# A change to a kernel

A Trainium2 kernel in raw Bass. Each change is traced through the code before it is run; then its result is given, and at the end why.

## The inputs

From the reference program:

~~~python
D_MODEL = 1024
BATCH = 1
SEQ = 1024
DEPTH = 1
D_MIX = D_MODEL
D_POOL = D_MIX // 2
POOL_WINDOWS = (2, 4, 8, 16)
N_POOL_GROUPS = len(POOL_WINDOWS)
POOL_GROUP = D_POOL // N_POOL_GROUPS
HEAD_DIM = 64
D_ATTN = D_MIX - D_POOL
N_HEADS = D_ATTN // HEAD_DIM
N_KV_HEADS = 2
GQA_GROUP = N_HEADS // N_KV_HEADS
D_KV = N_KV_HEADS * HEAD_DIM
WINDOW = 128
BLOCK = 128
IN_WIDTHS = (D_POOL, D_POOL, D_ATTN, D_KV, D_KV, D_ATTN)
D_IN = sum(IN_WIDTHS)
EPS = 1e-6
NEG_INF = -1e30
CHUNK = 64
Q_BLOCK = 128
H_FOX = 8
H_CHK = 8
W_FOX = H_FOX * HEAD_DIM
W_CHK = H_CHK * HEAD_DIM
LEFT_CHUNKS = 8
MAX_REL = 128
N_REL = 2 * MAX_REL + 1
N_BRANCH = 2
D_FF = 4 * D_MODEL
NEG = -1e30
N_IN = 3 * W_FOX + H_FOX + 3 * W_CHK + N_BRANCH * D_MODEL
SPLITS = tuple(np.cumsum([W_FOX, W_FOX, W_FOX, H_FOX, W_CHK, W_CHK, W_CHK]).tolist())
_drawn_inputs = setup_inputs
def setup_inputs(seed=0):
    out = dict(first_inputs(seed))
    for name, value in second_inputs(seed + 1).items():
        if name != "x":
            out[name + "_2"] = value
    return out
def setup_inputs(seed=0):
    import zlib
    import numpy as np
    out = dict(_drawn_inputs(seed))
    spreads = {}
    factors = {'attn_sinks': 5.432,
     'norm1_2': 8.0,
     'rel_bias_2': 3.264,
     'norm2_2': 3.597,
     'final_norm_2': 2.673}
    for name, (base, spread) in spreads.items():
        noise = np.random.default_rng([zlib.crc32(name.encode()), seed]).standard_normal(out[name].shape)
        drawn = base * np.exp(spread * noise) if base else spread * noise
        out[name] = __import__('jax').numpy.asarray(drawn.astype(out[name].dtype))
    for name, factor in factors.items():
        out[name] = (out[name] * factor).astype(out[name].dtype)
    return out
~~~

## The kernel

This version passes the check below. Parts that the changes do not touch are left out, as marked.

~~~python
from contextlib import ExitStack
import concourse.bass as bass
from concourse import mybir
ALU = mybir.AluOpType
ACT = mybir.ActivationFunctionType
F32 = mybir.dt.float32
F32R = mybir.dt.float32r
BF16 = mybir.dt.bfloat16
P = 128
S = 1024
D = 1024
NB = S // P
KT = D // P
HALF = 512
HD = 64
NH = 8
EPS = 1e-6
BIG = 1e30
BAND = 5 * P
REL = BAND + P - 1
POOL_WINDOWS = (2, 4, 8, 16)
PAD = 16
G_POOL = 0
G_K1, G_V1 = 8, 9
G_SWA = 10
G_OUT1 = 18
G_FORGET = 26
G_HEADS2 = 27
G_GATES2 = 51
G_OUT2 = 75
G_MLP = 83
G_END = 147
C_POOL, C_PGATE, C_Q, C_K, C_V, C_AGATE = 0, 512, 1024, 1536, 1664, 1792
C_QA, C_KA, C_VA, C_F, C_QC, C_KC, C_VC, C_GA, C_GB = 0, 512, 1024, 1536, 1544, 2056, 2568, 3080, 4104
CONST_LOADS = 10
CONSTS_MADE = 14
SWA, CHK, FOX = 0, 1, 2
KEY_BLOCKS = {SWA: 2, FOX: 8, CHK: 5}
PAIRS = 4
TWO, THREE, TAIL, NONE = range(4)
FILL = {TWO: (1, 1, 1, 1, 1, 0, 1, 1, 1, 1, 1, 1, 0, 1, 1, 1, 1, 1),
        THREE: (2, 2, 2, 2, 1, 1, 1, 1, 1, 1, 1, 1, 1, 1, 1, 1, 2, 2),
        TAIL: (0, 0, 0, 1, 0, 1, 0, 1, 0, 1, 0, 1, 0, 1, 0, 1, 0, 0),
        NONE: (0,) * 18}
def chunk_ends(kind):
    ends, total = [], 0
    for n, steps in enumerate(FILL[kind]):
        total += steps
        if steps and total % KT == 0:
            ends.append(n)
    return ends
ENDS = {k: chunk_ends(k) for k in FILL}
Y_PAIR = (2, 0, 1, 3)
K_PARTS = [(0, 0), (0, 1), (1, 0), (1, 1)]
def fill_of(r):
    return TWO if r in (0, 2 * PAIRS - 1) else THREE
def keys_of(kind, qb):
    n = min(qb + 1, KEY_BLOCKS[kind])
    return qb + 1 - n, n
def units_of(kind):
    out, first = [], 0
    for qb in range(NB):
        for hh in range(2):
            k0, n = keys_of(kind, qb)
            groups = [(k0 + a, min(4, n - a)) for a in range(0, n, 4)]
            out.append((qb, hh, groups, first))
            first += len(groups)
    return out, first
def score_parts(nk):
    if nk == 1:
        return [2 * P]
    if nk == 5:
        return [3 * P, 2 * P]
    return [min(4, nk - a) * P for a in range(0, nk, 4)]
def score_at(nk):
    parts = score_parts(nk)
    return HALF - parts[0] if len(parts) == 2 else 0
UNITS = {k: units_of(k)[0] for k in (SWA, FOX, CHK)}
GROUPS = {k: units_of(k)[1] for k in (SWA, FOX, CHK)}
GROUP0 = {SWA: 0, CHK: PAIRS * GROUPS[SWA], FOX: PAIRS * (GROUPS[SWA] + GROUPS[CHK])}
class Count:
    def __init__(self, eng, sem):
        self.eng, self.sem, self.at, self.n = eng, sem, 0, 0
    def done(self, ins):
        ins.then_inc(self.sem, 1)
        self.n += 1
    def wait(self):
        self.eng.wait_ge(self.sem, self.at + self.n)
    def loop(self, times, per, body):
        start = self.at + self.n
        with self.eng.Fori(0, times) as i:
            self.at, self.n = start + i * per, 0
            body(i)
            assert self.n == per, (self.n, per)
        self.at, self.n = start + times * per, 0
def build(nc, x, w_in, pool_w, pool_scale, attn_sinks, w_out, norm_pre, norm_post, norm1_2, w_in_2,
          forget_bias_2, rel_tail, w_branch_a_2, w_branch_b_2, w_out_2, norm2_2, w_up_2, w_down_2,
          final_norm_2, out):
    c_rows = nc.dram_tensor("c_rows", (NH, S), F32, kind="Internal").ap()
    rel_rows = nc.dram_tensor("rel_rows", (NH, 768), F32, kind="Internal").ap()
    rel_copies = nc.dram_tensor("rel_copies", (NH, P * REL), F32, kind="Internal").ap()
    x1_store = nc.dram_tensor("x1_store", (P, KT, S), F32, kind="Internal").ap()
    base = (nc.sbuf_base + 31) // 32 * 32
    KB = 1024
    used = {"top": base}
    def place(name, shape, dtype, offset):
        return nc.alloc_sbuf_tensor_at(name, shape, dtype, offset=offset)
    def keep(name, shape, dtype):
        size = 4 if dtype in (F32, F32R) else 2
        for n in shape[1:]:
            size *= n
        t = place(name, shape, dtype, used["top"])
        used["top"] += (size + 31) // 32 * 32
        return t
# ... lines 115 to 125 left out
    causal_b = keep("causal_b", [P, P], BF16)
    gains = keep("gains", [P, 5, KT], F32)
    pscale = keep("pscale", [P, 4], F32)
    sinks = keep("sinks", [P, NH], F32)
    slopes = keep("slopes", [P, NH], F32)
    pair_c = keep("pair_c", [P, 2, 4], F32)
    o_seq = keep("o_seq", [P, 2, P], F32)
    counts = keep("counts", [P, 4, PAD], F32)
    fbias = keep("fbias", [NH, 1], F32)
    least = keep("least", [P, 2], F32)
    total = keep("total", [P, 4], F32)
    sink_p = keep("sink_p", [P, 4], F32)
    inv_total = keep("inv_total", [P, 2], F32)
    eps_col = keep("eps_col", [P, 1], F32)
    X0 = used["top"]
    X = place("X", [P, KT, S], F32, X0)
    O0 = X0 + 32 * KB
    O = place("O", [P, KT, S], F32, O0)
    T0 = O0 + 32 * KB
    def t_at(name, shape, dtype, kib):
        return place(name, shape, dtype, T0 + kib * KB)
# ... lines 147 to 154 left out
    s_gate = t_at("s_gate", [P, S], F32, 23)
    poolw = t_at("poolw", [P, 4, P], F32, 27)
    fix = t_at("fix", [P, PAD], F32, 29)
    tmp = t_at("tmp", [P, S], F32, 0)
    q_st = [t_at("q_st0", [P, 2, S], F32R, 4), place("q_st1", [P, 2, S], F32R, X0)]
    k_hi = [t_at("k_hi0", [P, 2, S], F32R, 12), place("k_hi1", [P, 2, S], F32R, X0 + 8 * KB)]
    k_lo = [t_at("k_lo0", [P, 2, S], F32R, 20), place("k_lo1", [P, 2, S], F32R, X0 + 16 * KB)]
    v_seq = [t_at("v_seq0", [P, NB, P], F32, 28), place("v_seq1", [P, NB, P], F32, X0 + 24 * KB)]
    probs = t_at("probs", [P, 2, S], F32, 32)
    probs_t = t_at("probs_t", [P, 4, 4 * P], F32, 40)
    bias_fox = [[t_at("bias_fox00", [P, S], F32, 48), place("bias_fox01", [P, S], F32, O0 + 12 * KB)],
                [t_at("bias_fox10", [P, S], F32, 52), t_at("bias_fox11", [P, S], F32, 56)]]
    bias_chk = [t_at("bias_chk0", [P, 2, BAND], F32, 48), t_at("bias_chk1", [P, 2, BAND], F32, 53)]
    q_swa1 = t_at("q_swa1", [P, 2, S], F32R, 34)
    probs_swa = t_at("probs_swa", [P, 2, 2 * P], F32, 32)
    probs_t_swa = t_at("probs_t_swa", [P, 4, 2 * P], F32, 42)
    bias_swa = [t_at("bias_swa0", [P, 2, 2 * P], F32, 46), t_at("bias_swa1", [P, 2, 2 * P], F32, 48)]
    z_swa = t_at("z_swa", [P, S], F32, 50)
    dist = t_at("dist", [P, 256], F32, 58)
    outside = t_at("outside", [P, 256], F32, 59)
    BUF = {SWA: dict(q=[q_st[0], q_swa1], kh=[k_hi[0]] * 2, kl=[k_lo[0]] * 2, v=[v_seq[0]] * 2,
                     probs=probs_swa, probs_t=probs_t_swa, bias=bias_swa),
           FOX: dict(q=q_st, kh=k_hi, kl=k_lo, v=v_seq, probs=probs, probs_t=probs_t, bias=bias_fox),
           CHK: dict(q=q_st, kh=k_hi, kl=k_lo, v=v_seq, probs=probs, probs_t=probs_t, bias=bias_chk)}
    addend = t_at("addend", [P, 2, S], F32, 32)
    f_z, f_e, f_w, f_l = (place(f"f_{n}", [NH, S], F32, O0 + 4 * i * KB) for i, n in enumerate("zewl"))
    rel_in = t_at("rel_in", [NH, 257], F32, 51)
    rel_ext = t_at("rel_ext", [NH, 768], F32, 53)
    o_hi = place("o_hi", [P, KT, S], F32R, X0)
    o_lo = place("o_lo", [P, KT, S], F32R, O0)
    g_z = t_at("g_z", [P, 2, S], F32, 4)
    merge = t_at("merge", [P, KT, S], F32, 12)
    g_m = t_at("g_m", [P, 2, S], F32, 44)
    relu = t_at("relu", [P, 2, S], F32, 32)
    hid = t_at("hid", [P, 2, S], F32, 40)
    u_hi = t_at("u_hi", [P, KT, S], F32R, 0)
    u_lo = place("u_lo", [P, KT, S], F32R, O0)
    y_out = t_at("y_out", [P, 4, D], F32, 0)
    x_in = place("x_in", [P, NB, D], F32, O0)
    def f32(ap):
        return ap.bitcast(F32)
    with ExitStack() as ctx:
        ps = ctx.enter_context(nc.psum_tensor("ps", [P, 8, HALF], F32))
        def pair(n):
            return ps[:, 2 * n:2 * n + 2, :].rearrange("p b n -> p (b n)")
        def bank(n, cols=HALF):
            return ps[:, n, 0:cols]
        def sem(name):
            return ctx.enter_context(nc.semaphore(name))
        x_loaded = [sem(f"x_loaded{i}") for i in range(NB)]
        consts_loaded = sem("consts_loaded")
        raw_loaded = [sem("raw_loaded0"), sem("raw_loaded1")]
        consts_made = sem("consts_made")
        pool_made = sem("pool_made")
        hi_made = sem("hi_made")
        weights_split = sem("weights_split")
        halves_done = sem("halves_done")
        pairs_free = sem("pairs_free")
        own = sem("dve_own")
        x_turned = sem("x_turned")
        x_copied = sem("x_copied")
        operand_hi = sem("operand_hi")
        operand_ready = sem("operand_ready")
        squared = sem("squared")
        summed = sem("summed")
        mean_done = sem("mean_done")
        root_made = sem("root_made")
        diag_made = sem("diag_made")
        spread_done = sem("spread_done")
        rstd_ready = sem("rstd_ready")
        pooled_ready = sem("pooled_ready")
        mixed = sem("mixed")
        pair_consts = sem("pair_consts")
        bias_masked = sem("bias_masked")
        act_steps = sem("act_steps")
# ... lines 230 to 239 left out
        turned = sem("turned")
        turned_copied = sem("turned_copied")
        pv_done = sem("pv_done")
        o_scaled = sem("o_scaled")
# ... lines 244 to 268 left out
        block = ctx.enter_context(nc.Block())
        w_in_v = w_in.rearrange("(k p) n -> p k n", p=P)
        w_in2_v = w_in_2.rearrange("(k p) n -> p k n", p=P)
        w_out_v = w_out.rearrange("(k p) n -> p k n", p=P)
        w_out2_v = w_out_2.rearrange("(k p) n -> p k n", p=P)
        wa_v = w_branch_a_2.rearrange("(k p) n -> p k n", p=P)
        wb_v = w_branch_b_2.rearrange("(k p) n -> p k n", p=P)
        up_v = w_up_2.rearrange("(k p) n -> p k n", p=P)
        down_v = w_down_2.rearrange("(c k p) n -> c p k n", k=KT, p=P)
        @block.sync
        def _(sp):
            def load(before, slot, src):
                if before is not None:
                    sp.wait_ge(weights_split, before - 1)
                    sp.sem_inc(slots_begun)
                sp.dma_start(raw[:, slot], src).then_inc(raw_loaded[slot], 16)
            def chunk(g, w, col, w_second=None, first=False):
                if not isinstance(col, int):
                    col = sp.snap(col)
                for half in range(2):
                    if w_second is None:
                        src = w[:, 4 * half:4 * half + 4, bass.ds(col, P)]
                    else:
                        src = (w, w_second)[half][:, :, bass.ds(col, P)]
                    load(None if first else 2 * g + half, half, src)
            for i in range(2):
                sp.dma_start(x_in[:, i], x[0, i * P:(i + 1) * P, :]).then_inc(x_loaded[i], 16)
            chunk(0, w_in_v, C_POOL, first=True)
            for i in range(2, NB):
                sp.dma_start(x_in[:, i], x[0, i * P:(i + 1) * P, :]).then_inc(x_loaded[i], 16)
            chunk(1, w_in_v, C_PGATE)
            with sp.Fori(1, 4) as i:
                chunk(G_POOL + 2 * i, w_in_v, C_POOL + i * P)
                chunk(G_POOL + 2 * i + 1, w_in_v, C_PGATE + i * P)
            chunk(G_K1, w_in_v, C_K)
            chunk(G_V1, w_in_v, C_V)
            with sp.Fori(0, PAIRS) as j:
                chunk(G_SWA + 2 * j, w_in_v, C_Q + j * P)
                chunk(G_SWA + 2 * j + 1, w_in_v, C_AGATE + j * P)
            with sp.Fori(0, 8) as i:
                chunk(G_OUT1 + i, w_out_v, i * P)
            for half in range(2):
                for n, col in enumerate((C_F, C_QC)):
                    load(2 * (G_FORGET + half) + n, n, w_in2_v[:, 4 * half:4 * half + 4, col:col + P])
            for n, col in ((1, C_KC), (2, C_VC)):
                chunk(G_HEADS2 + n, w_in2_v, col)
            for g0, cols, j0 in ((G_HEADS2, (C_QC, C_KC, C_VC), 1), (G_HEADS2 + 12, (C_QA, C_KA, C_VA), 0)):
                with sp.Fori(j0, PAIRS) as j:
                    for n in range(3):
                        chunk(g0 + 3 * j + n, w_in2_v, cols[n] + j * P)
            with sp.Fori(0, 8) as i:
                chunk(G_GATES2 + 3 * i, w_in2_v, C_GA + i * P)
                chunk(G_GATES2 + 3 * i + 1, w_in2_v, C_GB + i * P)
                chunk(G_GATES2 + 3 * i + 2, wa_v, i * P, w_second=wb_v)
# ... lines 323 to 335 left out
        def _(pool):
# ... lines 337 to 341 left out
            made.done(pool.iota(dist[:], [[-1, 256]], base=P, channel_multiplier=1,
                                allow_small_or_imprecise_dtypes=True))
            for g in range(4):
                made.done(pool.iota(counts[:, g, :], [[1, PAD]], base=1, channel_multiplier=0,
                                    allow_small_or_imprecise_dtypes=True))
            made.wait()
            for t in (ident, ident_b):
# ... lines 349 to 355 left out
            pool.affine_select(out=outside[:], in_=outside[:], compare_op=ALU.is_ge, fill=BIG,
                               base=-1, pattern=[[1, 256]], channel_multiplier=-1).then_inc(consts_made, 1)
            for h in range(NH):
                pool.memset(slopes[:, h:h + 1], 2.0 ** -(h + 1)).then_inc(consts_made, 1)
            pool.memset(mean_w[:], 1.0 / D).then_inc(consts_made, 1)
            pool.memset(ones[:], 1.0).then_inc(consts_made, 1)
            def chunk(g, first=False):
                for half in range(2):
                    pool.wait_ge(raw_loaded[half], 16 * (g + 1))
                    if not first:
                        pool.wait_ge(halves_done, 2 * g + half - 1)
                    pool.tensor_tensor(w_hi[:, half].rearrange("p k n -> p (k n)"),
                                       raw[:, half].rearrange("p k n -> p (k n)"),
                                       ones[:, 0:1].broadcast_to([P, 4 * P]), ALU.mult).then_inc(hi_made, 1)
                    pool.wait_ge(hi_made, 2 * g + half + 1)
                    pool.tensor_tensor(w_lo[:, half], raw[:, half], f32(w_hi[:, half]),
                                       ALU.subtract).then_inc(weights_split, 1)
            def chunks(g0, g1):
                with pool.Fori(g0, g1) as g:
                    chunk(g)
            pool.wait_ge(consts_made, CONSTS_MADE)
            chunk(0, first=True)
            chunks(1, G_OUT1 + 1)
            for k in range(KT - 1):
# ... lines 380 to 387 left out
        def _(pe):
            def k_step(g, k, to, dist_, hi=h_hi, lo=h_lo, ready=None, split=None, order=None):
# ... lines 390 to 400 left out
                dst = to if split is None or half == 0 else split
                first = k == 0 or (split is not None and kk == 0)
                last = k == KT - 1 or (split is not None and kk == 3)
                w1, w2 = w_hi[:, slot, kk], w_lo[:, slot, kk]
                for n in range(2):
                    c = slice(n * HALF, (n + 1) * HALF)
                    o = bank(2 * dst + n)
                    pe.matmul(o, w1, hi[:, k, c], start=first, stop=False)
                    pe.matmul(o, w1, lo[:, k, c], start=False, stop=False)
                    mm = pe.matmul(o, w2, hi[:, k, c], start=False, stop=last)
                if kk == 3:
                    mm.then_inc(halves_done, 1)
            def chunk(g, to, dist_=2, **operand):
                for k in range(KT):
                    k_step(g, k, to, dist_, **operand)
            def mean_square(n):
                pe.wait_ge(summed, KT * (n + 1))
                if n == 2:
                    pe.wait_ge(addend_made, KT)
                for b in range(NB):
                    mm = pe.matmul(ps[:, 6, b:b + 1], sumsq[:, b * P:(b + 1) * P], mean_w[:],
                                   start=True, stop=True)
                mm.then_inc(mean_done, 1)
            def spread_rms(n):
                pe.wait_ge(diag_made, n + 1)
                for b in range(2):
                    mm = pe.matmul(bank(6 + b), ones[:], diag[:, b * HALF:(b + 1) * HALF],
                                   start=True, stop=True)
                mm.then_inc(spread_done, 1)
            def turn_v(g_v, pair_no, group0):
                pe.wait_ge(pairs_free, g_v + 3)
                pe.wait_ge(turned_copied, 1 + group0)
                for b in range(NB):
                    mm = pe.transpose(ps[:, 6 + b // 4, (b % 4) * P:(b % 4 + 1) * P],
                                      tmp[:, b * P:(b + 1) * P], ident[:])
                mm.then_inc(v_turned, 1)
            def turn_heads(pair_no, qb):
                pe.wait_ge(o_scaled, 1 + 16 * pair_no + 2 * qb + 2)
                pe.wait_ge(heads_stored, 1 + pair_no * NB + qb)
                pe.transpose(bank(3, P), o_seq[:, qb % 2], ident[:]).then_inc(heads_turned, 1)
            def attention(kind, pair_no, group0, st, kv=None, g_v=None, v_no=None, g_next=None, fill=NONE,
# ... lines 442 to 445 left out
                def scores(n):
# ... lines 447 to 451 left out
                    key, parts, start = k0 * P, score_parts(nk), score_at(nk)
                    for i, w in enumerate(parts):
                        cols = slice(key, key + w)
                        o = ps[:, 4 + i, start:start + w]
                        pe.matmul(o, lhs, buf["kh"][st][:, head, cols], start=True, stop=False)
                        if kind == FOX and i == len(parts) - 1:
                            diagonal = nk * P - P - (key - k0 * P) + start
                            pe.matmul(ps[:, 4 + i, diagonal:diagonal + P], ident_b[:], causal_b[:],
                                      start=False, stop=False, skip_group_check=True)
                        mm = pe.matmul(o, lhs, buf["kl"][st][:, head, cols], start=False, stop=True)
                        key, start = key + w, 0
                    mm.then_inc(scored, 1)
                def turn(n):
                    _, _, groups, g = units[n]
                    k0 = groups[0][0]
                    pe.wait_ge(probs_ready, u0 + n + 1)
                    for gi, (kb, cnt) in enumerate(groups):
                        pe.wait_ge(turned_copied, 1 + group0 + max(g + gi - 1, 0))
                        for b in range(cnt):
                            at_ = (kb - k0 + b) * P
                            mm = pe.transpose(ps[:, 6 + (g + gi) % 2, b * P:(b + 1) * P],
                                              buf["probs"][:, n % 2, at_:at_ + P], ident[:])
                        mm.then_inc(turned, 1)
                def weigh(n):
                    _, hh, groups, g = units[n]
                    head = hh if kv is None else kv
                    pe.wait_ge(o_scaled, 1 + u0 + n)
                    for gi, (kb, cnt) in enumerate(groups):
                        pe.wait_ge(turned_copied, 1 + group0 + (g + gi + 1))
                        for b in range(cnt):
                            mm = pe.matmul(bank(2, HD), buf["probs_t"][:, (g + gi) % 4, b * P:(b + 1) * P],
                                           buf["v"][st][:, kb + b, head * HD:(head + 1) * HD],
                                           start=(gi == 0 and b == 0),
                                           stop=(gi == len(groups) - 1 and b == cnt - 1))
                        mm.then_inc(pv_done, 1)
# ... lines 487 to 507 left out
            for i in range(NB):
                pe.wait_ge(x_loaded[i], 16)
                for m in range(2):
                    n = 2 * i + m
                    if n >= 8:
                        pe.wait_ge(x_copied, n - 7)
                    for b in range(4):
                        k = 4 * m + b
# ... lines 516 to 519 left out
                    mm.then_inc(x_turned, 1)
            pe.wait_ge(x_copied, 2 * NB)
            def mix(g):
                pe.wait_ge(pooled_ready, g + 1)
                pe.wait_ge(cat_ready, g)
                pe.wait_ge(consts_loaded, CONST_LOADS * 16)
                for b in range(2):
                    mm = pe.matmul(bank(4 + b), poolw[:, g], pooled[:, b * HALF:(b + 1) * HALF],
                                   start=True, stop=True)
                mm.then_inc(mixed, 1)
            for g in range(4):
# ... lines 531 to 587 left out
            for c in range(4):
                def up(i, b):
                    chunk(G_MLP + 16 * c + 2 * i + b, b, hi=u_hi, lo=u_lo, ready=(operand_ready, 4 * KT + 1))
                first = 0
                if c == 0:
                    up(0, 0)
                    mean_square(3)
                    up(0, 1)
                    spread_rms(3)
                    first = 1
                with pe.Fori(first, 4) as i:
                    up(i, 0)
                    up(i, 1)
# ... lines 601 to 603 left out
            def turn_result(i, ks):
                for k in ks:
                    mm = pe.transpose(ps[:, 2 * Y_PAIR[i % 4] + k // 4, (k % 4) * P:(k % 4 + 1) * P],
                                      X[:, k, i * P:(i + 1) * P], ident[:])
                if ks[-1] == KT - 1:
                    mm.then_inc(y_turned, 1)
            pe.wait_ge(x_gained, KT - 1)
            turn_result(0, range(KT - 1))
            pe.wait_ge(pairs_free, G_END + 2)
            for i in (1, 2):
                turn_result(i, range(KT - 1))
            pe.wait_ge(x_gained, KT)
            for i in range(3):
                turn_result(i, [KT - 1])
            mean_square(4)
            for i in range(3, NB):
                if i == 3:
                    pe.wait_ge(scale_ready, 1)
                else:
                    pe.wait_ge(y_made[i % 2], (i - 4) // 2 + 1)
                turn_result(i, range(KT))
        @block.scalar
        def _(act):
            mine = Count(act, act_steps)
            def load(dst, src):
                act.dma_start(dst, src, allow_slow_non_contiguous=True).then_inc(consts_loaded, 16)
            for n, v in enumerate((norm_pre[0], norm_post[0], norm1_2[0], norm2_2[0], final_norm_2)):
                load(gains[:, n], v.rearrange("(k p) -> p k", p=P))
            load(pscale[:], pool_scale[0].rearrange("(k p) -> p k", p=P))
            load(poolw[:], pool_w[0].rearrange("g c d -> c g d"))
            load(sinks[:], attn_sinks[0:1, :].broadcast_to([P, NH]))
            load(fbias[:], forget_bias_2.rearrange("a h -> h a"))
            load(rel_in[:], rel_tail)
            def operand_hi_k(k, src, gain, hi=h_hi):
                scale = 1.0 if gain is None else gains[:, gain, k:k + 1]
                act.activation(hi[:, k], src[:, k], ACT.Copy, scale=scale).then_inc(operand_hi, 1)
            def square(n, k, src):
                if KT * n + k >= 2:
                    act.wait_ge(summed, KT * n + k - 1)
                act.activation(sq[:, k % 2], src[:, k], ACT.Square).then_inc(squared, 1)
            def inverse_rms(n, readers):
                act.wait_ge(mean_done, n + 1)
                act.activation(rms[:, 1], bank(6, NB), ACT.Sqrt, bias=eps_col[:, 0:1]).then_inc(root_made, 1)
                if n in (1, 4):
                    return
                act.wait_ge(spread_done, n + 1)
                if readers is not None:
                    act.wait_ge(*readers)
                act.activation(rstd[:], pair(3), ACT.Copy).then_inc(rstd_ready, 1)
            def round_q(g, q, hh):
                act.wait_ge(pairs_free, g + 3)
                a = slice(0, HD) if hh == 0 else slice(HD, P)
                act.activation(q[a, hh], tmp[a], ACT.Copy, scale=-(HD ** -0.5)).then_inc(staged_hi, 1)
            def round_k(g, k, part):
                act.wait_ge(pairs_free, g + 3)
                hh, moved = part
                a = slice(0, HD) if hh == 0 else slice(HD, P)
                dst = slice(0, HD) if hh == moved else slice(HD, P)
                act.activation(k[dst, hh], tmp[a], ACT.Copy).then_inc(staged_hi, 1)
            def store_v(n, v):
                act.wait_ge(v_turned, n)
                act.activation(v[:].rearrange("p b n -> p (b n)"), pair(3), ACT.Copy).then_inc(v_ready, 1)
            def attention(kind, pair_no, group0, st, events):
                u0, buf = pair_no * 16, BUF[kind]
                for n in range(16 + 3):
                    if n < 16:
                        qb, hh, _, _ = UNITS[kind][n]
                        cols = keys_of(kind, qb)[1] * P
                        s = n % 2
                        act.wait_ge(masked, 1 + u0 + n + 1)
                        d = n % 4
                        act.wait_ge(o_scaled, 1 + u0 + max(n - 3, 0))
                        if kind == SWA:
                            act.activation(sink_p[:, d:d + 1], pair_c[:, st, hh:hh + 1], ACT.Exp, scale=-1.0,
                                           bias=least[:, s:s + 1])
                        row = buf["probs"][:, s, 0:cols]
                        act.activation(row, row, ACT.Exp, scale=-1.0, bias=least[:, s:s + 1],
                                       accum_out=total[:, d:d + 1]).then_inc(probs_ready, 1)
                    events(n)
                    if 1 <= n <= 16:
                        _, _, groups, g = UNITS[kind][n - 1]
                        for gi, (_, cnt) in enumerate(groups):
                            act.wait_ge(turned, 1 + group0 + (g + gi + 1))
                            act.wait_ge(pv_done, 1 + group0 + max(g + gi - 3, 0))
                            act.activation(buf["probs_t"][:, (g + gi) % 4, 0:cnt * P],
                                           bank(6 + (g + gi) % 2, cnt * P),
                                           ACT.Copy).then_inc(turned_copied, 1)
            for n in range(2 * NB):
                i, m = n // 2, n % 2
                act.wait_ge(x_turned, n + 1)
                act.activation(X[:, 4 * m:4 * m + 4, i * P:(i + 1) * P],
                               ps[:, n % 8].rearrange("p (k n) -> p k n", k=4), ACT.Copy).then_inc(x_copied, 1)
            act.wait_ge(consts_loaded, 16 * CONST_LOADS)
            act.wait_ge(x_copied, 2 * NB)
            act.activation(sink_p[:], pscale[:], ACT.Copy).then_inc(turned_copied, 1)
            for k in range(KT):
                operand_hi_k(k, X, 0)
            for k in range(KT):
                square(0, k, X)
            act.wait_ge(rel_made, 1)
            act.dma_start(rel_rows, rel_ext[:]).then_inc(rel_stored, 16)
            inverse_rms(0, None)
            act.wait_ge(rel_stored, 16)
            for h in range(NH):
                act.dma_start(rel_copies[h].rearrange("(p n) -> p n", n=REL),
                              rel_rows[h:h + 1, 0:REL].broadcast_to([P, REL])).then_inc(band_stored, 16)
            for g in range(4):
                act.wait_ge(pairs_free, 2 * g + 1 + 3)
                act.wait_ge(cat_ready, g)
                act.activation(s_gate[:], z_gate[:], ACT.Silu).then_inc(gated, 1)
            for part in K_PARTS:
                round_k(G_K1, k_hi[0], part)
            store_v(1, v_seq[0])
            def pair_constants(j):
                act.activation(pair_c[:, j % 2, 0:2], sinks[:, 2 * j:2 * j + 2], ACT.Copy, scale=-1.0)
                act.activation(pair_c[:, j % 2, 2:4], slopes[:, 2 * j:2 * j + 2],
                               ACT.Copy).then_inc(pair_consts, 1)
            def gate_of(j):
                act.wait_ge(pairs_free, G_SWA + 2 * j + 1 + 3)
                act.activation(O[:, 4 + j], z_swa[:], ACT.Silu).then_inc(gated, 1)
            def concatenated(k):
                if k == 0:
                    act.wait_ge(halves_done, 2 * G_OUT1)
                if k >= 4:
                    act.wait_ge(heads_stored, 1 + (k - 3) * NB)
                operand_hi_k(k, O, None)
            pair_constants(0)
            for hh in range(2):
                round_q(G_SWA, q_st[0], hh)
            for j in range(PAIRS):
                def events(n):
                    if n == 0:
                        gate_of(j)
                    if j + 1 == PAIRS:
                        if n % 2 and n // 2 < KT - 1:
                            concatenated(n // 2)
                        return
                    if n == 2:
                        pair_constants(j + 1)
                    if 1 <= n - ENDS[TWO][0] <= 2:
                        round_q(G_SWA + 2 * (j + 1), BUF[SWA]["q"][(j + 1) % 2], n - ENDS[TWO][0] - 1)
                attention(SWA, j, GROUPS[SWA] * j, j % 2, events)
            concatenated(KT - 1)
            for k in range(KT):
                act.wait_ge(pairs_free, G_OUT1 + k + 3)
                square(1, k, O)
            inverse_rms(1, None)
            for k in range(KT):
                act.wait_ge(x_updated, k + 1)
                operand_hi_k(k, X, 2)
            act.dma_start(x1_store, X[:]).then_inc(x1_stored, 16)
            for k in range(KT):
                square(2, k, X)
            inverse_rms(2, (pairs_free, G_OUT1 + 2))
            act.wait_ge(band_stored, 16 * NH)
            def load_bias(kind, j, st):
                for hh in range(2):
                    if kind == FOX:
                        act.dma_start(bias_fox[st][hh][:], c_rows[2 * j + hh:2 * j + hh + 1, :].broadcast_to([P, S])
                                      ).then_inc(bias_loaded, 16)
                    else:
                        rows = rel_copies[2 * j + hh:2 * j + hh + 1, P - 1:P - 1 + P * (REL - 1)]
                        act.dma_start(bias_chk[st][:, hh],
                                      rows.rearrange("a (p n) -> p (a n)", n=REL - 1)[:, 0:BAND]
                                      ).then_inc(bias_loaded, 16)
# ... lines 769 to 773 left out
            def forget_step(n):
                if n == 2:
                    act.wait_ge(f_scaled, 1)
                    act.activation(f_e[:], f_w[:], ACT.Exp, scale=-1.0).then_inc(f_exp, 1)
                if n == 6:
                    act.wait_ge(f_scaled, 2)
                    act.activation(f_l[:], f_w[:], ACT.Ln).then_inc(f_exp, 1)
                if n == 8:
                    act.wait_ge(f_scaled, 3)
                    act.wait_ge(f_exp, 2)
                    act.activation(f_w[:], f_l[:], ACT.Exp, scale=-1.0).then_inc(f_exp, 1)
# ... lines 785 to 818 left out
            for k in range(KT):
                act.activation(o_hi[:, k], O[:, k], ACT.Copy).then_inc(branch_hi, 1)
            with act.Fori(1, 8) as i:
                for b in range(2):
# ... lines 823 to 825 left out
            for k in range(KT):
                act.wait_ge(merged, k + 1)
                operand_hi_k(k, merge, None)
            act.wait_ge(halves_done, 2 * G_OUT2)
            for k in range(KT):
                act.dma_start(X[:, k], x1_store[:, k]).then_inc(x1_loaded[k], 16)
            for k in range(KT):
                act.wait_ge(pairs_free, G_OUT2 + k + 3)
                operand_hi_k(k, X, 3, u_hi)
                square(3, k, X)
            inverse_rms(3, (pairs_free, G_OUT2 + 2))
            for c in range(4):
                def up(i):
                    for b in range(2):
                        g = G_MLP + 16 * c + 2 * i + b
                        act.wait_ge(pairs_free, g + 3)
                        mine.done(act.activation(hid[:, b], relu[:, b], ACT.Square))
                        mine.wait()
                        act.wait_ge(halves_done, 2 * (G_MLP + 16 * c))
                        act.activation(h_hi[:, bass.ds(2 * i + b, 1)].rearrange("p a n -> p (a n)"),
                                       hid[:, b], ACT.Copy).then_inc(hid_hi, 1)
                mine.loop(4, 2, up)
            for k in range(KT):
                act.wait_ge(pairs_free, G_END - KT + k + 3)
                square(4, k, X)
                act.activation(X[:, k], X[:, k], ACT.Copy, scale=gains[:, 4, k:k + 1]).then_inc(x_gained, 1)
            inverse_rms(4, None)
            act.wait_ge(scale_ready, 1)
            for i in range(1, NB, 2):
                act.wait_ge(y_turned, i + 1)
                if i >= 4:
                    act.wait_ge(out_stored[i % 4], 16)
                act.activation(y_out[:, i % 4], pair(Y_PAIR[i % 4]), ACT.Copy,
                               scale=rms[:, 2, i:i + 1]).then_inc(y_made[1], 1)
        @block.vector
        def _(dve):
            mine = Count(dve, own)
            def operand_lo(s, k, src, gain, hi=h_hi, lo=h_lo):
                dve.wait_ge(operand_hi, KT * s + k + 1)
                if gain is None:
                    ins = dve.tensor_tensor(lo[:, k], src[:, k], f32(hi[:, k]), ALU.subtract)
                else:
                    ins = dve.scalar_tensor_tensor(out=lo[:, k], in0=src[:, k], scalar=gains[:, gain, k:k + 1],
                                                   in1=f32(hi[:, k]), op0=ALU.mult, op1=ALU.subtract)
                ins.then_inc(operand_ready, 1)
            def add_square(n, k):
                dve.wait_ge(squared, KT * n + k + 1)
                if k == 0:
                    if n:
                        dve.wait_ge(mean_done, n)
                    dve.tensor_copy(sumsq[:], sq[:, 0]).then_inc(summed, 1)
                else:
                    dve.wait_ge(summed, KT * n + k)
                    dve.tensor_tensor(sumsq[:], sumsq[:], sq[:, k % 2], ALU.add).then_inc(summed, 1)
            def inverse_root(n):
                dve.wait_ge(root_made, n + 1)
                ms, root, y, t = (rms[:, c] for c in range(4))
                mine.done(dve.tensor_scalar(ms, bank(6, NB), EPS, None, ALU.add))
                step(dve.reciprocal(y, root))
                step(dve.tensor_tensor(t, ms, y, ALU.mult))
                step(dve.tensor_tensor(t, t, y, ALU.mult))
                step(dve.tensor_scalar(t, t, -0.5, 1.5, ALU.mult, ALU.add))
                if n == 4:
                    dve.tensor_tensor(y, y, t, ALU.mult).then_inc(scale_ready, 1)
                    return
                step(dve.tensor_tensor(y, y, t, ALU.mult))
                for b in range(NB):
                    ins = dve.tensor_scalar(diag[:, b * P:(b + 1) * P], ident[:], y[:, b:b + 1], None, ALU.mult)
                ins.then_inc(diag_made, 1)
            def step(ins):
                mine.done(ins)
                mine.wait()
            def leave(g, to, dst, norm):
                dve.wait_ge(halves_done, 2 * g + 2)
                dve.wait_ge(rstd_ready, max(norm, 1))
                dve.tensor_tensor(dst, pair(to), rstd[:], ALU.mult).then_inc(pairs_free, 1)
                dve.wait_ge(pairs_free, g + 3)
            def rest_q(hi, q, hh):
                dve.wait_ge(staged_hi, hi + hh + 1)
                a, b = (slice(0, HD), slice(HD, P)) if hh == 0 else (slice(HD, P), slice(0, HD))
                ins = dve.scalar_tensor_tensor(out=q[b, hh], in0=tmp[a], scalar=-(HD ** -0.5),
                                               in1=f32(q[a, hh]), op0=ALU.mult, op1=ALU.subtract)
                if hh == 1:
                    ins.then_inc(staged, 1)
            def rest_k(hi, k, lo, part):
                hh, moved = part
                dve.wait_ge(staged_hi, hi + 2 * hh + moved + 1)
                a = slice(0, HD) if hh == 0 else slice(HD, P)
                dst = slice(0, HD) if hh == moved else slice(HD, P)
                ins = dve.tensor_tensor(lo[dst, hh], tmp[a], f32(k[a, hh]), ALU.subtract)
                if part == (1, 1):
                    ins.then_inc(staged, 1)
            def store(pair_no, qb):
                dve.wait_ge(heads_turned, 1 + pair_no * NB + (qb + 1))
                c = slice(qb * P, (qb + 1) * P)
                if pair_no < PAIRS:
                    o = O[:, 4 + pair_no, c]
                    ins = dve.tensor_tensor(o, bank(3, P), o, ALU.mult)
                else:
                    ins = dve.tensor_copy(O[:, pair_no % (2 * PAIRS), c], bank(3, P))
                ins.then_inc(heads_stored, 1)
            def attention(kind, pair_no, group0, st, events):
# ... lines 928 to 945 left out
                def scale(n):
# ... lines 947 to 950 left out
                    if kind == SWA:
                        mine.done(dve.tensor_tensor(inv_total[:, s:s + 1], den, sink_p[:, d:d + 1], ALU.add))
                        mine.wait()
                        den = inv_total[:, s:s + 1]
# ... lines 955 to 959 left out
                                      inv_total[:, s:s + 1], None, ALU.mult).then_inc(o_scaled, 1)
                for n in range(16 + 2):
                    if n < 16:
                        mask(n)
                    events(n)
                    if n >= 2:
                        scale(n - 2)
                    if n == 1 and pair_no not in (0, PAIRS):
                        store(pair_no - 1, NB - 1)
                    if n >= 5 and n % 2:
                        store(pair_no, (n - 5) // 2)
            dve.memset(pair_c[:], 0.0).then_inc(pairs_free, 1)
            dve.memset(eps_col[:], EPS).then_inc(pairs_free, 1)
            dve.memset(least[:], 0.0).then_inc(masked, 1)
            dve.memset(inv_total[:], 0.0).then_inc(o_scaled, 1)
            dve.memset(total[:], 0.0).then_inc(heads_stored, 1)
            mine.done(dve.memset(u_pad[:, 0:PAD], 0.0))
            mine.done(dve.memset(rel_ext[:], 0.0))
            dve.wait_ge(consts_made, CONSTS_MADE)
            for g, w in enumerate(POOL_WINDOWS):
                mine.done(dve.tensor_scalar(counts[:, g], counts[:, g], float(w), None, ALU.min))
            mine.wait()
            mine.done(dve.reciprocal(counts[:].rearrange("p g n -> p (g n)"),
                                     counts[:].rearrange("p g n -> p (g n)")))
            dve.wait_ge(consts_loaded, 16 * CONST_LOADS)
            mine.done(dve.tensor_scalar(rel_ext[:, 511:767], rel_in[:, 0:256], -1.0, None, ALU.mult))
            mine.wait()
            dve.tensor_scalar(rel_ext[:, 0:511], rel_ext[:, 0:511], rel_ext[:, 511:512], None,
                              ALU.add).then_inc(rel_made, 1)
            for k in range(KT):
                operand_lo(0, k, X, 0)
            for k in range(KT):
                add_square(0, k)
            inverse_root(0)
            for g, w in enumerate(POOL_WINDOWS):
                leave(G_POOL + 2 * g, 0, u_pad[:, PAD:], 0)
                src, sh = u_pad, 1
                for dst in (sum_a, sum_b, sum_a, sum_b)[:g + 1]:
                    lo = 2 * sh - 1
                    mine.done(dve.tensor_tensor(dst[:, lo:], src[:, lo:], src[:, lo - sh:PAD + S - sh], ALU.add))
                    mine.wait()
                    src, sh = dst, 2 * sh
                if g:
                    dve.wait_ge(mixed, g)
                mine.done(dve.tensor_tensor(fix[:], src[:, PAD:2 * PAD], counts[:, g], ALU.mult))
                dve.scalar_tensor_tensor(out=pooled[:, PAD:], in0=src[:, 2 * PAD:], scalar=1.0 / w,
                                         in1=u_pad[:, 2 * PAD:], op0=ALU.mult, op1=ALU.subtract)
                mine.wait()
                dve.tensor_tensor(pooled[:, 0:PAD], fix[:], u_pad[:, PAD:2 * PAD],
                                  ALU.subtract).then_inc(pooled_ready, 1)
                if g:
                    dve.wait_ge(gated, g)
                leave(G_POOL + 2 * g + 1, 1, z_gate[:], 0)
                dve.wait_ge(gated, g + 1)
                dve.wait_ge(mixed, g + 1)
                dve.scalar_tensor_tensor(out=O[:, g], in0=pair(2), scalar=pscale[:, g:g + 1], in1=s_gate[:],
                                         op0=ALU.mult, op1=ALU.mult).then_inc(cat_ready, 1)
                dve.wait_ge(cat_ready, g + 1)
# ... lines 1018 to 1022 left out
            def bias_of(j):
                dve.wait_ge(pair_consts, j + 1)
                for hh in range(2):
                    ins = dve.scalar_tensor_tensor(out=bias_swa[j % 2][:, hh], in0=dist[:],
                                                   scalar=pair_c[:, j % 2, 2 + hh:3 + hh], in1=outside[:],
                                                   op0=ALU.mult, op1=ALU.max)
                ins.then_inc(bias_masked, 1)
# ... lines 1030 to 1058 left out
            dve.wait_ge(operand_ready, KT + KT - 1)
            operand_lo(1, KT - 1, O, None)
            dve.wait_ge(operand_ready, 2 * KT)
            for k in range(KT):
                dve.wait_ge(halves_done, 2 * (G_OUT1 + k) + 2)
                dve.tensor_copy(O[:, k], pair(k % 2)).then_inc(pairs_free, 1)
                add_square(1, k)
            inverse_root(1)
            dve.wait_ge(spread_done, 2)
            def add_post(k):
                if k >= 2:
                    dve.wait_ge(x_updated, k - 1)
                dve.scalar_tensor_tensor(out=addend[:, k % 2], in0=O[:, k], scalar=gains[:, 1, k:k + 1],
                                         in1=pair(3), op0=ALU.mult, op1=ALU.mult).then_inc(addend_made, 1)
            add_post(0)
            add_post(1)
            for k in range(KT):
                if k + 2 < KT:
                    add_post(k + 2)
                operand_lo(2, k, X, 2)
            dve.wait_ge(halves_done, 2 * G_HEADS2 + 2)
            dve.tensor_copy(f_z[:], pair(0)[0:NH]).then_inc(pairs_free, 1)
            for k in range(KT):
                add_square(2, k)
            inverse_root(2)
            leave(G_HEADS2, 1, tmp[:], 2)
            for hh in range(2):
# ... lines 1086 to 1093 left out
            def mask_band(r, st):
                dve.wait_ge(bias_loaded, 32 * (r + 1))
                for hh in range(2):
                    dve.memset(bias_chk[st][0:HD, hh, 576:640], BIG)
                    ins = dve.memset(bias_chk[st][HD:P, hh, 0:64], BIG)
                ins.then_inc(bias_masked, 1)
            mask_band(0, 0)
            def forget_step(n):
                if n == 0:
                    step(dve.tensor_tensor(f_z[:], f_z[:], rstd[0:NH], ALU.mult))
                if n == 1:
                    step(dve.tensor_scalar(f_z[:], f_z[:], fbias[:, 0:1], None, ALU.add))
                    dve.scalar_tensor_tensor(out=f_w[:], in0=f_z[:], scalar=-1.0, in1=f_z[:], op0=ALU.mult,
                                             op1=ALU.max).then_inc(f_scaled, 1)
# ... lines 1108 to 1168 left out
            def merge_branches(i):
                g = G_GATES2 + 3 * i
                dve.wait_ge(halves_done, 2 * (g + 2) + 2)
                dve.wait_ge(gated, 8 + 2 * i + 2)
                dve.tensor_tensor(g_m[:, 0], pair(2), g_z[:, 0], ALU.mult)
                dve.tensor_tensor(g_m[:, 1], pair(3), g_z[:, 1], ALU.mult).then_inc(pairs_free, 1)
                dve.wait_ge(pairs_free, g + 2 + 3)
                dve.tensor_tensor(merge[:, bass.ds(i, 1)].rearrange("p a n -> p (a n)"), g_m[:, 0], g_m[:, 1],
                                  ALU.add).then_inc(merged, 1)
                dve.wait_ge(merged, i + 1)
            merge_branches(0)
            def gates(i):
                for b in range(2):
                    leave(G_GATES2 + 3 * i + b, b, g_z[:, b], 2)
# ... lines 1183 to 1186 left out
            for k in range(KT - 1):
                operand_lo(3, k, merge, None)
            merge_branches(KT - 1)
            operand_lo(3, KT - 1, merge, None)
            def add_to_residual(g, to, n):
                dve.wait_ge(halves_done, 2 * g + 2)
                row = X[:, bass.ds(n, 1)].rearrange("p a n -> p (a n)")
                dve.tensor_tensor(row, pair(to), row, ALU.add).then_inc(pairs_free, 1)
# ... lines 1195 to 1230 left out
_ORDER = ["x", "w_in", "pool_w", "pool_scale", "attn_sinks", "w_out", "norm_pre", "norm_post", "norm1_2",
          "w_in_2", "forget_bias_2", "rel_tail", "w_branch_a_2", "w_branch_b_2", "w_out_2", "norm2_2",
          "w_up_2", "w_down_2", "final_norm_2"]
def kernel(**inputs):
# ... lines 1235 to 1243 left out
    for name in _ORDER:
        a = np.ascontiguousarray(given[name])
        arrays[f"in_{name}"] = a
        args.append(nc.dram_tensor(f"in_{name}", a.shape, mybir.dt.from_np(a.dtype), kind="ExternalInput").ap())
    out = nc.dram_tensor("out", (1, S, D), F32, kind="ExternalOutput").ap()
# ... lines 1249 to 1252 left out
~~~

## The check

Each version is built for the chip and then run in the instruction-level simulator with its race detector on. The run must end, and the outputs must be finite and agree with the reference within bounds. A version can fail by a data race, a semaphore race, a deadlock, NaN or inf, wrong values, a read of memory that it has not written, or a refusal by the build. The simulator fills memory that was never written with NaN and refuses most reads of bytes that still belong to an earlier tile. The race detector takes semaphore waits and drains, with what follows from them, as order. Queue order serves between TensorE's matmuls and transposes, except in the row-tile case below; on another engine it does not order a compute instruction's write after an earlier compute instruction's read, whatever the distance. It also counts as data races, when nothing orders them, two engines on one PSUM bank and 32-partition quadrant, reads included; two matmuls from different row tiles of one tiling mode into one bank and quadrant; and two Pool instructions in which different Q7 cores both read or both write the same 16 partitions, the cores being counted from each operand's start partition. A wait on an engine's compute instruction covers its earlier compute instructions. Most reads of SBUF or PSUM bytes last written under another tensor's name are refused, padding included.

## Change 1, to the kernel above

~~~diff
--- before.py
+++ after.py
@@ -32,7 +32,7 @@
 G_END = 147
 C_POOL, C_PGATE, C_Q, C_K, C_V, C_AGATE = 0, 512, 1024, 1536, 1664, 1792
 C_QA, C_KA, C_VA, C_F, C_QC, C_KC, C_VC, C_GA, C_GB = 0, 512, 1024, 1536, 1544, 2056, 2568, 3080, 4104
-CONST_LOADS = 10
+CONST_LOADS = 9
 CONSTS_MADE = 14
 SWA, CHK, FOX = 0, 1, 2
 KEY_BLOCKS = {SWA: 2, FOX: 8, CHK: 5}
@@ -178,7 +178,7 @@
            CHK: dict(q=q_st, kh=k_hi, kl=k_lo, v=v_seq, probs=probs, probs_t=probs_t, bias=bias_chk)}
     addend = t_at("addend", [P, 2, S], F32, 32)
     f_z, f_e, f_w, f_l = (place(f"f_{n}", [NH, S], F32, O0 + 4 * i * KB) for i, n in enumerate("zewl"))
-    rel_in = t_at("rel_in", [NH, 257], F32, 51)
+    rel_in = t_at("rel_in", [NH, 257], F32, 30)
     rel_ext = t_at("rel_ext", [NH, 768], F32, 53)
     o_hi = place("o_hi", [P, KT, S], F32R, X0)
     o_lo = place("o_lo", [P, KT, S], F32R, O0)
@@ -202,6 +202,7 @@
         def sem(name):
             return ctx.enter_context(nc.semaphore(name))
         x_loaded = [sem(f"x_loaded{i}") for i in range(NB)]
+        gain_loaded = sem("gain_loaded")
         consts_loaded = sem("consts_loaded")
         raw_loaded = [sem("raw_loaded0"), sem("raw_loaded1")]
         consts_made = sem("consts_made")
@@ -293,8 +294,9 @@
                     load(None if first else 2 * g + half, half, src)
             for i in range(2):
                 sp.dma_start(x_in[:, i], x[0, i * P:(i + 1) * P, :]).then_inc(x_loaded[i], 16)
-            chunk(0, w_in_v, C_POOL, first=True)
             for i in range(2, NB):
+                if i == 5:
+                    chunk(0, w_in_v, C_POOL, first=True)
                 sp.dma_start(x_in[:, i], x[0, i * P:(i + 1) * P, :]).then_inc(x_loaded[i], 16)
             chunk(1, w_in_v, C_PGATE)
             with sp.Fori(1, 4) as i:
@@ -627,13 +629,16 @@
             mine = Count(act, act_steps)
             def load(dst, src):
                 act.dma_start(dst, src, allow_slow_non_contiguous=True).then_inc(consts_loaded, 16)
-            for n, v in enumerate((norm_pre[0], norm_post[0], norm1_2[0], norm2_2[0], final_norm_2)):
-                load(gains[:, n], v.rearrange("(k p) -> p k", p=P))
-            load(pscale[:], pool_scale[0].rearrange("(k p) -> p k", p=P))
-            load(poolw[:], pool_w[0].rearrange("g c d -> c g d"))
-            load(sinks[:], attn_sinks[0:1, :].broadcast_to([P, NH]))
-            load(fbias[:], forget_bias_2.rearrange("a h -> h a"))
-            load(rel_in[:], rel_tail)
+            act.dma_start(gains[:, 0], norm_pre[0].rearrange("(k p) -> p k", p=P),
+                          allow_slow_non_contiguous=True).then_inc(gain_loaded, 16)
+            def load_constants():
+                for n, v in enumerate((norm_post[0], norm1_2[0], norm2_2[0], final_norm_2)):
+                    load(gains[:, n + 1], v.rearrange("(k p) -> p k", p=P))
+                load(pscale[:], pool_scale[0].rearrange("(k p) -> p k", p=P))
+                load(poolw[:], pool_w[0].rearrange("g c d -> c g d"))
+                load(sinks[:], attn_sinks[0:1, :].broadcast_to([P, NH]))
+                load(fbias[:], forget_bias_2.rearrange("a h -> h a"))
+                load(rel_in[:], rel_tail)
             def operand_hi_k(k, src, gain, hi=h_hi):
                 scale = 1.0 if gain is None else gains[:, gain, k:k + 1]
                 act.activation(hi[:, k], src[:, k], ACT.Copy, scale=scale).then_inc(operand_hi, 1)
@@ -690,19 +695,23 @@
                                            ACT.Copy).then_inc(turned_copied, 1)
             for n in range(2 * NB):
                 i, m = n // 2, n % 2
+                if n == 2 * NB - 1:
+                    act.wait_ge(gain_loaded, 16)
+                    act.wait_ge(x_copied, n)
+                    operand_hi_k(0, X, 0)
                 act.wait_ge(x_turned, n + 1)
                 act.activation(X[:, 4 * m:4 * m + 4, i * P:(i + 1) * P],
                                ps[:, n % 8].rearrange("p (k n) -> p k n", k=4), ACT.Copy).then_inc(x_copied, 1)
-            act.wait_ge(consts_loaded, 16 * CONST_LOADS)
             act.wait_ge(x_copied, 2 * NB)
-            act.activation(sink_p[:], pscale[:], ACT.Copy).then_inc(turned_copied, 1)
-            for k in range(KT):
+            for k in range(1, KT):
                 operand_hi_k(k, X, 0)
+            load_constants()
+            act.activation(sink_p[:], gains[:, 0, 0:4], ACT.Copy).then_inc(turned_copied, 1)
             for k in range(KT):
                 square(0, k, X)
+            inverse_rms(0, None)
             act.wait_ge(rel_made, 1)
             act.dma_start(rel_rows, rel_ext[:]).then_inc(rel_stored, 16)
-            inverse_rms(0, None)
             act.wait_ge(rel_stored, 16)
             for h in range(NH):
                 act.dma_start(rel_copies[h].rearrange("(p n) -> p n", n=REL),
@@ -981,16 +990,16 @@
             mine.wait()
             mine.done(dve.reciprocal(counts[:].rearrange("p g n -> p (g n)"),
                                      counts[:].rearrange("p g n -> p (g n)")))
+            for k in range(KT):
+                operand_lo(0, k, X, 0)
+            for k in range(KT):
+                add_square(0, k)
+            inverse_root(0)
             dve.wait_ge(consts_loaded, 16 * CONST_LOADS)
             mine.done(dve.tensor_scalar(rel_ext[:, 511:767], rel_in[:, 0:256], -1.0, None, ALU.mult))
             mine.wait()
             dve.tensor_scalar(rel_ext[:, 0:511], rel_ext[:, 0:511], rel_ext[:, 511:512], None,
                               ALU.add).then_inc(rel_made, 1)
-            for k in range(KT):
-                operand_lo(0, k, X, 0)
-            for k in range(KT):
-                add_square(0, k)
-            inverse_root(0)
             for g, w in enumerate(POOL_WINDOWS):
                 leave(G_POOL + 2 * g, 0, u_pad[:, PAD:], 0)
                 src, sh = u_pad, 1
~~~

### Trace

1. The diff, hunk by hunk.
 - `CONST_LOADS` goes from 10 to 9.
 - `rel_in` moves from T0+51 KiB to T0+30 KiB; its shape stays [8, 257] F32, 1028 bytes per partition.
 - A new semaphore `gain_loaded` appears.
 - On sync, chunk 0 (both `raw` slots) is issued after x blocks 0 to 4 instead of after 0 and 1.
 - On scalar, the `gains[:, 0]` load counts on `gain_loaded`; the other loads become `load_constants()`.
 - `operand_hi_k(0, X, 0)` moves in front of the last X copy, the top-level wait on `consts_loaded` goes, `sink_p` is seeded from `gains[:, 0, 0:4]`, and `inverse_rms(0)` moves before the `rel_made` wait.
 - On vector, the `consts_loaded` wait and the `rel_ext` arithmetic move behind `inverse_root(0)`.

2. `CONST_LOADS`. `load_constants` issues norm_post, norm1_2, norm2_2 and final_norm_2 (4), then pscale, poolw, sinks, fbias, rel_in (5): 9 loads, 144 increments. The waits are `16 * CONST_LOADS` on vector and `CONST_LOADS * 16` in `mix`, both 144 and so the full total. `load(gains[:, n + 1], v...)` puts norm_post at 1 and final_norm_2 at 4, the old columns. `gain_loaded` gets one DMA and is waited at 16, the full count the Trainium skill requires before the data can be taken as landed.

3. `rel_in` at T0+30 KiB spans 30 to about 31.004 KiB. Printed neighbours: `poolw` 27 to 29, `fix` 29 to 29.06, `v_seq0` 28 to 32, `u_hi` 0 to 32, `k_lo0` 20 to 28, `y_out` 0 to 16, `merge` 12 to 44. `x_in` fills O0 to O0+32 KiB, ending exactly at T0. Could `v_seq0` overwrite it before it is read? Its printed first writer is `store_v(1, v_seq[0])` on scalar, behind `act.wait_ge(rel_made, 1)`. `rel_made` comes from the vector instruction that follows `mine.wait()` on the read of `rel_in`, so the read is over by then. `merge` and `u_hi` come far later.

4. Lines 147 to 154, with the pool buffers and maybe `sq`, `sumsq`, `diag`, are left out. Could those cover 30 KiB? `sq` and `sumsq` are in use for norm 3 while `u_hi` fills T0+0 to 32, and `diag` is written for `spread_rms(3)` while `u_hi` feeds matmuls, so none of those three can sit at 30 KiB. The pool buffers cannot be placed exactly from the printed lines; nothing printed shows a clash.

5. `rel_ext` at 53 to 56 KiB is now computed after `diag` and `sumsq` are written. Could they share bytes? In the old order ACT squared into `sq` without any order against the vector writes of `rel_ext`, and vector wrote `sumsq` and `diag` while the DMA out of `rel_ext` could be in flight. Overlap there would have been a race in a passing version, so they are disjoint, and the zeros from `dve.memset(rel_ext[:], 0.0)` survive. The memset is covered by the `mine.wait()` before the reciprocal of `counts`.

6. Sync. For i = 2, 3, 4 the x loads go out; at i = 5 `chunk(0, ..., first=True)` passes `before=None`, so it neither waits nor touches `slots_begun`; then blocks 5, 6, 7 and chunk 1. `raw_loaded` still gets 16 per slot for chunk 0 before chunk 1, and chunk 1 keeps its waits on `weights_split`. Each x block has its own semaphore. Pool merely receives chunk 0 later.

7. Early `operand_hi_k(0, X, 0)`. At n = 15, i = 7 and m = 1. X[:, 0] over all 1024 columns is written by the m = 0 copies, n = 0, 2, ..., 14. `act.wait_ge(x_copied, n)` is x_copied >= 15, which only copies 0 to 14 can have raised, so they are complete. The last copy writes X[:, 4:8], disjoint from row 0. Scale `gains[:, 0, 0:1]` is covered by the `gain_loaded` wait. Can the wait stall? PE needs `x_copied >= 8` for n = 15, already reached; nothing PE does is needed by ACT's wait on 15. No cycle.

8. `operand_hi` order: k = 0, then `range(1, KT)` after `x_copied >= 16`. Increments 1 to 8 stay in k order, matching `dve.wait_ge(operand_hi, KT * s + k + 1)`. Vector's `operand_lo(0, 0)` may now run during the final X copy: it reads X[:, 0], h_hi[:, 0] and gains column 0, all ordered by that increment, and writes h_lo[:, 0]. PE reaches matmuls only after `pe.wait_ge(x_copied, 2 * NB)`; `k_step`'s waits are partly left out, but the `operand_ready` counts are unaltered.

9. Removed scalar wait on `consts_loaded`: who relied on it? The `sink_p` seed now reads gains column 0, [P, 4] to [P, 4], already waited for; its value is replaced per slot by the Exp before use. `pair_constants(0)` reads `sinks`; `operand_hi_k(k, X, 2)` reads gains column 2; columns 3 and 4 come later. All sit behind `act.wait_ge(rel_made, 1)`, and vector issues that increment only after waiting for 144. `slopes` come with `consts_made`, which vector has also waited for. So the chain closes on `rel_made`.

10. Other readers of late constants: `poolw` in `mix` has its own wait. `pscale` on vector is read after the `pool_windows` leaves, behind the moved wait. `fbias` and gains 1 to 3 on vector come later still. `operand_lo(0, ...)` uses only column 0.

11. Deadlock around `inverse_rms(0)`. ACT: seed, squares 0 to 7 (k >= 2 waits summed >= k-1), then `mean_done`. Vector: `operand_lo` 0 to 7, `add_square` 0 to 7, `inverse_root(0)` on `root_made`, `diag_made`, then the constants, then `rel_made`, then `leave` on `rstd_ready`. ACT issued the constant loads before its squares and gets `spread_done` from PE after `diag_made`, so it reaches the `rel_made` wait with `rstd` done. Vector needs nothing from ACT between `root_made` and `rel_made` but already issued DMAs. Nothing waits in a ring.

12. Does `inverse_rms(0)` lose order on `eps_col`, formerly covered by `rel_made`? It waits on `mean_done`, which PE raises after `summed >= 8`; those vector instructions follow the memset of `eps_col`, and a wait covers earlier ones.

13. Vector's own count: the reciprocal of `counts` is no longer waited right after `rel_ext`, but `step` in `inverse_root` waits on the running total, which includes it. The running count has the same total. In `rel_ext`, the write of 511:767 is waited before 0:511 reads column 511.

14. Weighing: loads, counts and moved readers all close. The riskiest access is the read of `rel_in` from its new place beneath `v_seq0`, closed by `act.wait_ge(rel_made, 1)` ahead of `store_v`; residual doubt lies in left-out placements. The version is expected to pass.

Verdict before the run: it passes the check (chance of passing: 89 in 100).

### Result

The version passed the check.

## Why change 1 passed

A near version failed with a data race:

~~~text
RaceCondition: Single-core race (core 0)
WRITE(sumsq_77) without proper synchronization with prior op WRITE(rel_in_116) that updates consts_loaded to 144, but this WRITE only waited on consts_loaded >= 0. The prior op is SDMA packets on HWDGE queue of Activation (qActDynamicHW) engines 0,1,2,3,4,5,6,7 (#9 on engine 0).
Prior Instruction I-8811 : ACT DMACopy out=[dt.float32@rel_in_116_set:[[257, 8], [1, 257]]] in=[dt.float32@in_rel_tail_set:[[257, 8], [1, 257]]] queue=qActDynamicHW mode=Copy oob_is_err=True cce_op=AluOpType.bypass single_packet=False ant_dge_precooked=True  update:S[consts_loaded]+=16
[cut]
~~~

From that version to this one:

~~~diff
--- before.py
+++ after.py
@@ -179,5 +179,5 @@
     addend = t_at("addend", [P, 2, S], F32, 32)
     f_z, f_e, f_w, f_l = (place(f"f_{n}", [NH, S], F32, O0 + 4 * i * KB) for i, n in enumerate("zewl"))
-    rel_in = t_at("rel_in", [NH, 257], F32, 51)
+    rel_in = t_at("rel_in", [NH, 257], F32, 30)
     rel_ext = t_at("rel_ext", [NH, 768], F32, 53)
     o_hi = place("o_hi", [P, KT, S], F32R, X0)
~~~

`rel_in` most easily breaks. Its load is now issued on ACT after the eight h_hi rows and just before the squares, while vector runs `add_square(0, k)` before its wait on `consts_loaded`.

The near version, which differs only in leaving `rel_in` at 51 KiB, shows the result: WRITE(sumsq_77) and the DMA's WRITE(rel_in_116) touch common bytes, and the sumsq write "only waited on consts_loaded >= 0". In the kernel before the change the same bytes were safe, because `dve.wait_ge(consts_loaded, 16 * CONST_LOADS)` and the read of `rel_in` with `mine.wait()` stood before `add_square`.

The line that keeps this version right is `rel_in = t_at("rel_in", [NH, 257], F32, 30)`. `u_hi` covers T0+0 to T0+32 KiB while norm 3 still uses `sumsq`, so `sumsq` cannot lie at 30 KiB. Of the printed tensors that overlap it, `v_seq0` (28 to 32 KiB) is written first, `merge` and `u_hi` far later; the write of `v_seq0` by `store_v(1, v_seq[0])` follows `act.wait_ge(rel_made, 1)`, raised after the read.

The deciding rule, that two unordered writes to the same bytes race, comes from the check and the message. The Trainium skill adds that only a DMA's full semaphore count means its data has landed.

The trace in hindsight. Steps 3 and 4 decided it: step 3 ordered the read before `v_seq0`, and step 4 excluded `sq`, `sumsq` and `diag` from 30 KiB through `u_hi`. The trace never asked why `rel_in` left 51 KiB, which the near version's message answers: `sumsq` lies there. Step 4's pool buffers and step 8's `k_step` waits rested on left-out lines. The pass settles for the simulator that no left-out buffer clashes at 30 KiB; a run on the chip is not run.

To carry over. When a load and the wait for it move behind other work, list every write that now runs before that wait and check its bytes against the load's destination, since a shared address may have been safe only through the old order.
